# A change to a kernel

A Trainium2 kernel in raw Bass. Each change is traced through the code before it is run; then its result is given, and at the end why.

## The inputs

From the reference program:

~~~python
D_MODEL = 1024
BATCH = 1
SEQ = 256
DEPTH = 2
DEC_BATCH = 1
DEC_SEQ = 512
PAST_LEN = 128
GRID_W = 64
HEAD_DIM = 64
AXIAL_DIM = HEAD_DIM // 2
GQA_HEADS = 8
GQA_KV_HEADS = 2
GQA_GROUP = GQA_HEADS // GQA_KV_HEADS
DIFF_HEADS = 4
DIFF_V_DIM = 2 * HEAD_DIM
GQA_Q = GQA_HEADS * HEAD_DIM
GQA_KV = GQA_KV_HEADS * HEAD_DIM
DIFF_QK = DIFF_HEADS * 2 * HEAD_DIM
DIFF_V = DIFF_HEADS * DIFF_V_DIM
MIX_WIDTH = GQA_Q + DIFF_V
IN_WIDTH = GQA_Q + 2 * GQA_KV + 2 * DIFF_QK + DIFF_V
SPLITS = (GQA_Q, GQA_Q + GQA_KV, GQA_Q + 2 * GQA_KV, GQA_Q + 2 * GQA_KV + DIFF_QK, GQA_Q + 2 * GQA_KV + 2 * DIFF_QK)
D_FF = ((8 * D_MODEL + 3 * 256 - 1) // (3 * 256)) * 256
ROPE_THETA = 10000.0
Q_BLOCK = 128
NORM_EPS = 1e-6
DIFF_NORM_EPS = 1e-5
kernel_name = "hybrid_gqa_axial_diffattn_encoder"
_drawn_inputs = setup_inputs
def setup_inputs(seed: int = 0) -> dict:
    key = jax.random.key(seed)
    ks = jax.random.split(key, 18)
    f32 = jnp.float32
    def gain(k, shape):
        return 1.0 + 0.02 * jax.random.normal(k, shape, f32)
    return {
        "x_prompt": jax.random.normal(ks[0], (BATCH, SEQ, D_MODEL), f32),
        "x_sample": jax.random.normal(ks[1], (DEC_BATCH, DEC_SEQ, D_MODEL), f32),
        "w_in": jax.random.normal(ks[2], (DEPTH, D_MODEL, IN_WIDTH), f32) * D_MODEL ** -0.5,
        "w_out": jax.random.normal(ks[3], (DEPTH, MIX_WIDTH, D_MODEL), f32) * MIX_WIDTH ** -0.5,
        "attn_norm": gain(ks[4], (DEPTH, D_MODEL)),
        "gqa_q_norm": gain(ks[5], (DEPTH, HEAD_DIM)),
        "gqa_k_norm": gain(ks[6], (DEPTH, HEAD_DIM)),
        "diff_lambda_q1": 0.1 * jax.random.normal(ks[7], (DEPTH, HEAD_DIM), f32),
        "diff_lambda_k1": 0.1 * jax.random.normal(ks[8], (DEPTH, HEAD_DIM), f32),
        "diff_lambda_q2": 0.1 * jax.random.normal(ks[9], (DEPTH, HEAD_DIM), f32),
        "diff_lambda_k2": 0.1 * jax.random.normal(ks[10], (DEPTH, HEAD_DIM), f32),
        "diff_sub_norm": gain(ks[11], (DEPTH, DIFF_V_DIM)),
        "ffn_norm": gain(ks[12], (DEPTH, D_MODEL)),
        "w_gate_up": jax.random.normal(ks[13], (DEPTH, D_MODEL, 2 * D_FF), f32) * D_MODEL ** -0.5,
        "w_down": jax.random.normal(ks[14], (DEPTH, D_FF, D_MODEL), f32) * D_FF ** -0.5,
        "final_norm": gain(ks[15], (D_MODEL,)),
    }
def setup_inputs(seed=0):
    import zlib
    import numpy as np
    out = dict(_drawn_inputs(seed))
    spreads = {}
    factors = {'gqa_q_norm': 8.0,
     'gqa_k_norm': 8.0,
     'diff_lambda_q2': 4.136,
     'diff_sub_norm': 3.656,
     'ffn_norm': 3.2,
     'final_norm': 2.842}
    for name, (base, spread) in spreads.items():
        noise = np.random.default_rng([zlib.crc32(name.encode()), seed]).standard_normal(out[name].shape)
        drawn = base * np.exp(spread * noise) if base else spread * noise
        out[name] = __import__('jax').numpy.asarray(drawn.astype(out[name].dtype))
    for name, factor in factors.items():
        out[name] = (out[name] * factor).astype(out[name].dtype)
    return out
~~~

## The kernel

This version passes the check below. Parts that the changes do not touch are left out, as marked.

~~~python
import concourse.bass as bass
from concourse import mybir
from contextlib import ExitStack
F32 = mybir.dt.float32
# ... lines 5 to 10 stand in the diff
P = 128
D = 1024
KT = D // P
T_PROMPT, T_SAMPLE = 2, 4
T = T_PROMPT + T_SAMPLE
TOK = T * P
HALF_TOK = TOK // 2
L = 2
HD = 64
DIFF_V = 512
FF = 2816
# ... lines 22 to 24 left out
COLS = 512
PROJ = [(512, 256, 4, 2), (0, 512, 2, 8), (768, 512, 2, 8), (1280, 512, 2, 8), (1792, 512, 2, 0)]
G_KV, G_Q, G_DQ, G_DK, G_DV = range(5)
# ... lines 28 to 33 left out
OUT_R = 4
# ... lines 35 to 41 left out
SPLIT = 2
assert CHUNKS % RAW == 0
GROUPS = [2, 4, 4, 4, 4, 4]
FIRST = [sum(GROUPS[:_g]) for _g in range(len(GROUPS))]
# ... lines 46 to 48 left out
RING = 8
RING_SLOT = [4, 5, 6, 7, 0, 1, 2, 3]
BANK_X, BANK_Y, BANK_Z = (0, 3), (1, 4), (2, 5)
# ... lines 52 to 59 left out
def operand(j, product):
    if j == 0:
        return OUT_R + {1: 0, 2: 1, 5: 4, 6: 5, 7: 7, 4: 9, 3: 10}[product]
    if j == 1 and product in (1, 2, 5, 6):
        return OUT_R + {1: 2, 2: 3, 5: 6, 6: 8}[product]
    if j == FT - 1:
        return stage_start(j) + {1: 0, 2: 2, 5: 3, 6: 4, 7: 6, 4: 8, 3: 9}[product]
    if product in (1, 2, 5, 6):
        return stage_start(j) + {1: 0, 2: 2, 5: 3, 6: 6}[product]
    if j == FT - 2:
        return stage_start(FT - 1) + {7: 1, 4: 5, 3: 7}[product]
    return stage_start(j + 1) + {7: 1, 4: 4, 3: 5}[product]
def group_of(j):
    g = max(i for i, f in enumerate(FIRST) if f <= j)
    return g, j - FIRST[g]
# ... lines 75 to 78 left out
OPERANDS = OUT_R + 7 * FT + 2 * FT
PRODUCT_1 = [operand(_j, 1) for _j in range(FT)]
# ... lines 81 to 103 left out
SOURCE = {}
for _j in range(FT):
    _gs, _us = (0, 1) if _j % 2 else (2, 3)
    SOURCE[operand(_j, 1)] = (_gs, ("gate", _j), 0, None)
    SOURCE[operand(_j, 2)] = (_gs, ("gate", _j), COLS, None)
    SOURCE[operand(_j, 5)] = (_gs, ("gate", _j), 0, combination(_j, 0))
    SOURCE[operand(_j, 6)] = (_gs, ("gate", _j), 0, combination(_j, 2))
    SOURCE[operand(_j, 7)] = (_us, ("up", _j), 0, combination(_j, 1))
    SOURCE[operand(_j, 4)] = (_gs, ("gate", _j), COLS, combination(_j, 3))
    SOURCE[operand(_j, 3)] = (_us, ("up", _j), COLS, None)
# ... lines 114 to 125 left out
BLOCKS = [(A11, 0), (A12, 0), (A11, 1), (A12, 1), (S1, 0), (A22, 0), (S2, 0), (S3, 0), (S4, 0), (A22, 1), (S1, 1),
# ... lines 127 to 129 left out
BLOCK_BANK = [5 + _e % 3 if _e < 15 else 6 + _e % 2 for _e in range(len(BLOCKS))]
BLOCK_BEFORE = [max([_i for _i in range(_e) if BLOCK_BANK[_i] == BLOCK_BANK[_e]], default=None) for _e in range(len(BLOCKS))]
def mixed_at(e):
    p, t = divmod(e, 6)
    if e < GROUPED:
# ... lines 135 to 140 stand in the diff
    return (0, T_PROMPT * P, t) if t < T_PROMPT else (T_PROMPT * P, T_SAMPLE * P, t - T_PROMPT)
def build(nc, x_prompt, x_sample, w_in, w_out, gqa_q_norm, gqa_k_norm, lam_vectors, sub_gains, gains, w_gate_up,
          w_down, ident_c, rope_c, laminit_c, y_prompt, y_sample):
    ctx = ExitStack()
    with ctx:
        def sb(name, shape, dt=F32, where=ctx):
            return where.enter_context(nc.sbuf_tensor(name, shape, dt))
        class Signal:
            def __init__(self, name, per, credit=0):
                self.sem = ctx.enter_context(nc.semaphore(name))
                self.per, self.credit = per, credit
# ... lines 152 to 162 stand in the diff
        probT = stage[:, 4:6, :].bitcast(F16).rearrange("p h (s k q) -> p h s k q", s=2, q=P)
        gain = sb("gain", [P, D])
        ident = sb("ident", [P, P])
# ... lines 166 to 173 stand in the diff
        lam_dif = sb("lam_dif", [P, L])
        lam_s = sb("lam_s", [P, 2, L])
        laminit = sb("laminit", [P, 2, L])
# ... lines 177 to 179 left out
        sub_all = sb("sub_all", [P, L])
# ... lines 181 to 193 left out
        ratio = sb("ratio", [P, T])
        eps_row = sb("eps_row", [P, T])
# ... lines 196 to 207 stand in the diff
            k_lo = sb("k_lo", [P, TOK], F32R, attn)
            mix = sb("mix", [P, T, P], F32, attn)
        lam_in = qkT[:, 0, 0:4 * L * HD].rearrange("p (i l d) -> p i l d", i=4, l=L)
# ... lines 211 to 221 stand in the diff
            actT_lo = sb("actT_lo", [P, GROUP, TOK], F32R, ffn)
        stage_flat = stage[:, :, :].rearrange("p t c -> p (t c)")
        def tile_part(j, i):
            at0 = (j % 2) * 4 * HALF_TOK + i * HALF_TOK
            return stage_flat[:, at0:at0 + HALF_TOK]
        def gate_pair(j):
            at0 = (j % 2) * 4 * HALF_TOK
            return stage_flat[:, at0:at0 + 2 * HALF_TOK]
        def up_pair(j):
            at0 = (j % 2) * 4 * HALF_TOK + 2 * HALF_TOK
            return stage_flat[:, at0:at0 + 2 * HALF_TOK]
        S1_AT = [HALF_TOK, HALF_TOK + COLS, 5 * HALF_TOK]
        def s1_row(p):
            return stage_flat[:, S1_AT[p]:S1_AT[p] + COLS]
        def block_of(b):
            if b < 3:
# ... lines 238 to 244 stand in the diff
            s = RING_SLOT[r % RING]
            if s == 7:
                return ring7_hi[:, :], ring7_lo[:, :]
            if s == 6:
                return ring6_hi[:, :], ring6_lo[:, :]
            if s >= 4:
                return x_hi[s - 4][:, :], x_lo[s - 4][:, :]
            cols = slice(s % 2 * COLS, (s % 2 + 1) * COLS)
            return w_hi[s // 2][:, cols], w_lo[s // 2][:, cols]
# ... lines 254 to 257 left out
        bank = ctx.enter_context(nc.psum_tensor("bank", [P, 8, 512], F32))
# ... lines 259 to 266 left out
        ident_loaded = Signal("ident_loaded", 0)
# ... lines 268 to 273 stand in the diff
        w_used = Signal("w_used", CHUNKS_IN - len(PROJ) + 2)
# ... lines 275 to 277 left out
        x_added = Signal("x_added", (4 + 2 * len(GROUPS)) * T)
# ... lines 279 to 332 left out
        ff_hi = Signal("ff_hi", OPERANDS)
        ff_lo = Signal("ff_lo", OPERANDS)
# ... lines 335 to 343 left out
        silu1_done = Signal("silu1_done", FT)
        silu2_done = Signal("silu2_done", FT)
        act_ready = Signal("act_ready", FT)
# ... lines 347 to 376 left out
        def at(i, n=1):
            return bass.ds(i, n)
        PARTS = (slice(0, T_PROMPT * P), slice(T_PROMPT * P, TOK))
# ... lines 380 to 385 stand in the diff
                x_sample[0, (t - T_PROMPT) * P:(t - T_PROMPT + 1) * P, :]
            engine.dma_start(x[:, t, :], src).then_inc(x_loaded[t].sem, 16)
        def row(ap):
            return ap.partition_broadcast(P)
        @block.sync
        def _(sp):
            load_x(sp, 0)
            sp.dma_start(ident[:, :], ident_c).then_inc(ident_loaded.sem, 16)
            def load(l, n, src, k, cols):
                if n < RAW and l:
                    sp.wait_ge(ff_lo.sem, ff_lo.at(l - 1, operand(FT - 1, 3 if n else 4)))
                elif n >= CHUNKS - RAW:
                    sp.wait_ge(ff_lo.sem, ff_lo.at(l, 2 * (n - CHUNKS + RAW) + 1))
# ... lines 399 to 448 left out
            for t in range(T):
                dst = y_prompt[0, t * P:(t + 1) * P, :] if t < T_PROMPT else \
                    y_sample[0, (t - T_PROMPT) * P:(t - T_PROMPT + 1) * P, :]
                sp.wait_ge(h_ready.sem, h_ready.at(L, t))
# ... lines 453 to 456 left out
        def _(pool):
            def lambda_loads():
                pool.dma_start(lam_in[:, :, :, :].rearrange("p i l d -> p (i l d)"),
                               row(lam_vectors.rearrange("i l d -> (i l d)"))).then_inc(lam_loaded.sem, 16)
                pool.dma_start(laminit[:, :, :], laminit_c).then_inc(laminit_loaded.sem, 16)
            def later_loads():
                for i, src in enumerate((gqa_q_norm, gqa_k_norm)):
                    pool.dma_start(qk_gain[:, i, :, :].rearrange("p l d -> p (l d)"),
                                   row(src.rearrange("l d -> (l d)"))).then_inc(const_loaded.sem, 16)
                pool.dma_start(sub_all[:, :], sub_gains).then_inc(const_loaded.sem, 16)
# ... lines 467 to 472 stand in the diff
                pool.wait_ge(mean_ready.sem, mean_ready.at(l, e))
                pool.tensor_tensor(out, mean, neg_half[:, 0:out.shape[1]], ALU.pow).then_inc(out_ready.sem, 1)
            def row_rms(l, m, t):
                e = T + POS[t] if m else t
                c = slice(t, t + 1)
                inverse_rms(l, e, ss[:, c], ss_done, ms[:, c], ms_done, rstd[:, c], rstd_done, eps_col[:, 0:1])
            def norm(l, m):
                for t in range(T):
                    row_rms(l, m, t)
                    if l == 0 and t == 3:
# ... lines 483 to 488 stand in the diff
                pool.tensor_tensor(r2[:, 0:COLS], r2[:, COLS:D], r1[:, 0:COLS], ALU.subtract).then_inc(s34_done.sem, 1)
            def fourth_row(l, p):
                r1 = h_rows[:, p, :]
                pool.wait_ge(block_tr.sem, block_tr.at(l, EVENT[A12, p]))
                pool.tensor_tensor(r1[:, COLS:D], r1[:, COLS:D], r1[:, 0:COLS],
                                   ALU.subtract).then_inc(s34_done.sem, 1)
            def first_combinations(l, j):
                gs, us = (0, 1) if j % 2 else (2, 3)
                gate, up = raw_of(gs), raw_of(us)
                pool.wait_ge(ff_loaded[us].sem, loaded(l, us, ("up", j)))
                pool.wait_ge(ff_lo.sem, ff_lo.at(l, operand(j, 1)))
                pool.tensor_tensor(gate[:, 0:COLS], up[:, 0:COLS], gate[:, 0:COLS],
                                   ALU.subtract).then_inc(t_done.sem, 1)
                pool.wait_ge(t_done.sem, t_done.at(l, combination(j, 0)))
                pool.tensor_tensor(up[:, 0:COLS], up[:, COLS:2 * COLS], up[:, 0:COLS],
                                   ALU.subtract).then_inc(t_done.sem, 1)
# ... lines 505 to 514 left out
            def split_low(l, p, part, i, b):
                cols = PARTS[part]
                hi, lo = ((q_hi, q_lo), (k_hi, k_lo))[i]
# ... lines 518 to 520 left out
            def split_both(l, p, part, i, b):
                cols = PARTS[part]
                hi = (q_hi, k_hi)[i]
# ... lines 524 to 526 left out
            def chunk_low(l, n):
                pool.wait_ge(w_hi_done.sem, w_hi_done.at(l, n))
                pool.tensor_tensor(w_lo[n % SPLIT][:, :], w_raw[n % RAW][:, :], w_hi[n % SPLIT][:, :].bitcast(F32),
                                   ALU.subtract).then_inc(w_lo_done.sem, 1)
            def split_chunk(l, n):
                pool.wait_ge(w_loaded[n % RAW].sem, (l * (CHUNKS // RAW) + n // RAW + 1) * 16)
                pool.wait_ge(USED[n - SPLIT][0].sem, USED[n - SPLIT][0].at(l, USED[n - SPLIT][1]))
                pool.tensor_copy(w_hi[n % SPLIT][:, :], w_raw[n % RAW][:, :]).then_inc(w_hi_done.sem, 1)
                chunk_low(l, n)
            def head_rms(l, p, t):
# ... lines 537 to 541 left out
                pool.tensor_scalar(mix[:, t, :], mix[:, t, :], orstd[:, c], None, ALU.mult).then_inc(mix_diff.sem, 1)
            pool.wait_ge(pool_consts.sem, 2)
            for l in range(L):
                norm(l, 0)
                if l == 0:
                    later_loads()
# ... lines 548 to 553 stand in the diff
                        e = g * T + t
                        b = t % 2
                        if e >= 2:
# ... lines 557 to 562 stand in the diff
                for p in range(4):
                    for part in range(2):
# ... lines 565 to 589 left out
                third_row(l, 2)
                fourth_row(l, 2)
# ... lines 592 to 597 stand in the diff
            def high(l, n0, turn, used, event):
                act.wait_ge(w_loaded[n0 % RAW].sem, (l * (CHUNKS // RAW) + (turn + 1)) * 16)
                if used is not None:
                    act.wait_ge(used.sem, used.at(l, event))
                act.activation(w_hi[n0 % SPLIT][:, :], w_raw[n0 % RAW][:, :], ACT.Copy).then_inc(w_hi_done.sem, 1)
            def high_at(l, n):
                if n < SPLIT:
# ... lines 605 to 608 left out
            def output_high(l, r):
                n = CHUNKS_IN + 4 + r // 2
                act.wait_ge(w_loaded[n % RAW].sem, (l * (CHUNKS // RAW) + n // RAW + 1) * 16)
                act.activation(ring_of(r)[0], w_raw[n % RAW][:, r % 2 * COLS:(r % 2 + 1) * COLS],
                               ACT.Copy).then_inc(ff_hi.sem, 1)
            def operand_high(l, r):
                s, what, off, made = SOURCE[r]
                act.wait_ge(ff_loaded[s].sem, loaded(l, s, what))
                if made is not None:
                    act.wait_ge(t_done.sem, t_done.at(l, made))
                if r < RING - 1:
                    act.wait_ge(late_used.sem, late_used.at(l, r - OUT_R))
                elif r == RING - 1:
                    act.wait_ge(out_done.sem, out_done.at(l, 2 * T - 2))
                elif r - RING == OUT_R - 1:
# ... lines 624 to 630 stand in the diff
            act.wait_ge(pool_consts.sem, 1)
            act.activation(hms[:, 0, :], neg_half[:, :], ACT.Exp)
# ... lines 633 to 705 left out
            def keep_p1(l, j):
                act.wait_ge(ff_used.sem, ff_used.at(l, USED_AT[operand(j, 1)] - 1))
                if j >= 2:
                    act.wait_ge(actT_lo_done.sem, actT_lo_done.at(l, j - 2))
                act.activation(tile_part(j, 0), bank[:, BANK_X[j % 2], 0:HALF_TOK], ACT.Copy).then_inc(p1_kept.sem, 1)
            def keep_u2(l, j):
                act.wait_ge(ff_used.sem, ff_used.at(l, USED_AT[operand(j, 6)] - 1))
                if j >= 2:
                    act.wait_ge(act_ready.sem, act_ready.at(l, j - 2))
                act.activation(tile_part(j, 2), bank[:, BANK_X[j % 2], 0:HALF_TOK], ACT.Copy).then_inc(u2_kept.sem, 1)
            def keep_u3(l, j):
                act.wait_ge(ff_used.sem, ff_used.at(l, USED_AT[operand(j, 7)] - 1))
# ... lines 718 to 730 stand in the diff
                    g, kk = group_of(j - GROUP)
                    act.wait_ge(ff_used.sem, ff_used.at(l, USED_AT[down_operand(g, 1, kk)] - 1))
                act.wait_ge(act_ready.sem, act_ready.at(l, j))
                act.activation(actT_hi[:, k, :], gate_pair(j), ACT.Copy).then_inc(actT_hi_done.sem, 1)
            def copy_qkT(l, g, t):
# ... lines 736 to 738 left out
                act.activation(qkT[:, b0:b0 + nb, t * P:(t + 1) * P],
                               bank[:, BANK_T + t % 2, 0:nb * P].rearrange("p (k q) -> p k q", q=P), ACT.Copy,
                               scale=HD ** -0.5 if g in (G_Q, G_DQ) else 1.0).then_inc(qkT_done.sem, 1)
# ... lines 742 to 769 left out
            def exp(l, e, t, h):
                S = seq_of(t)[1]
# ... lines 772 to 775 left out
            def split_high(part, dst, b):
                cols = PARTS[part]
# ... lines 778 to 783 left out
            def probT_high(l, e, t, h, b, scale):
                nk = seq_of(t)[1] // P
                act.wait_ge(pT_tr[h].sem, pT_tr[h].at(l, e))
                act.activation(probT[:, b, 0, 0:nk, :],
                               bank[:, BANK_PT + b, 0:nk * P].rearrange("p (k q) -> p k q", q=P), ACT.Copy,
                               scale=scale).then_inc(pT_hi[h].sem, 1)
# ... lines 790 to 797 left out
            def squares(l, p, t):
                act.wait_ge(o_done.sem, o_done.at(l, p * T + t))
                b = t % 2
                act.activation(headsq[:, b * P:(b + 1) * P], bank[:, BANK_O, 0:P], ACT.Square,
                               scale=1 / 8, accum_out=oss[:, t:t + 1]).then_inc(oss_done.sem, 1)
# ... lines 803 to 830 left out
            for l in range(L):
# ... lines 832 to 836 left out
                for g, (_, _, k, _) in enumerate(PROJ):
                    for c in range(KT // k):
# ... lines 839 to 842 left out
                        if g and c == 2:
                            for t in range(T):
# ... lines 845 to 850 stand in the diff
                        if c == KT // k - 1:
# ... lines 852 to 930 left out
        def _(dve):
# ... lines 932 to 947 left out
            def first_combinations(l, j):
# ... lines 949 to 951 left out
                dve.wait_ge(ff_lo.sem, ff_lo.at(l, operand(j, 1)))
                dve.tensor_tensor(gate[:, 0:COLS], up[:, 0:COLS], gate[:, 0:COLS],
                                   ALU.subtract).then_inc(t_done.sem, 1)
                dve.wait_ge(t_done.sem, t_done.at(l, combination(j, 0)))
                dve.tensor_tensor(up[:, 0:COLS], up[:, COLS:2 * COLS], up[:, 0:COLS],
                                   ALU.subtract).then_inc(t_done.sem, 1)
            def second_combinations(l, j):
                gs, us = (0, 1) if j % 2 else (2, 3)
                gate, up = raw_of(gs), raw_of(us)
                dve.wait_ge(ff_lo.sem, ff_lo.at(l, operand(j, 5)))
                if j == 1:
                    dve.wait_ge(t_done.sem, t_done.at(l, combination(0, 3)))
                dve.tensor_tensor(gate[:, 0:COLS], up[:, COLS:2 * COLS], gate[:, 0:COLS],
                                   ALU.subtract).then_inc(t_done.sem, 1)
                dve.wait_ge(t_done.sem, t_done.at(l, combination(j, 2)))
# ... lines 967 to 987 stand in the diff
                dve.wait_ge(h_ready.sem, h_ready.at(l, T + POS[p + 3]))
# ... lines 989 to 991 left out
                dve.tensor_tensor(r1[:, 0:COLS], s1_row(p), r1[:, 0:COLS], ALU.subtract).then_inc(s12_done.sem, 1)
            def gate_first(l, j):
                dve.wait_ge(ff_used.sem, ff_used.at(l, USED_AT[operand(j, 2)] - 1))
                dve.wait_ge(p1_kept.sem, p1_kept.at(l, j))
                dve.tensor_tensor(tile_part(j, 0), tile_part(j, 0), bank[:, BANK_Z[j % 2], 0:HALF_TOK],
                                  ALU.add).then_inc(c11_done.sem, 1)
            def up_second(l, j):
                dve.wait_ge(ff_used.sem, ff_used.at(l, USED_AT[operand(j, 5)] - 1))
                dve.wait_ge(u3_kept.sem, u3_kept.at(l, j))
                dve.tensor_tensor(tile_part(j, 3), tile_part(j, 3), bank[:, BANK_Y[j % 2], 0:HALF_TOK],
                                  ALU.add).then_inc(c22_done.sem, 1)
            def up_first(l, j):
                dve.wait_ge(ff_used.sem, ff_used.at(l, USED_AT[operand(j, 3)] - 1))
                dve.wait_ge(u2_kept.sem, u2_kept.at(l, j))
                dve.tensor_tensor(tile_part(j, 2), tile_part(j, 2), bank[:, BANK_Y[j % 2], 0:HALF_TOK],
                                  ALU.add).then_inc(c12_done.sem, 1)
            def gated(l, j):
# ... lines 1009 to 1015 stand in the diff
                dve.tensor_tensor(actT_lo[:, k, :], gate_pair(j), actT_hi[:, k, :].bitcast(F32),
                                  ALU.subtract).then_inc(actT_lo_done.sem, 1)
            def transposed_low(l, t):
                for b in range(2):
                    e = 2 * t + b
                    dve.wait_ge(hT_hi_done.sem, hT_hi_done.at(l, e))
                    dst = (slice(None), slice(4 * b, 4 * b + 4), slice(t * P, (t + 1) * P))
                    dve.tensor_tensor(hT_lo[dst], bank[:, BANK_T + b, :].rearrange("p (k q) -> p k q", q=P),
                                      hT_hi[dst].bitcast(F32), ALU.subtract).then_inc(hT_lo_done.sem, 1)
            def add_down(l, g, c, t):
                o = down_order(c).index(t)
                dve.wait_ge(ff_used.sem, ff_used.at(l, USED_AT[down_operand(g, c, GROUPS[g] - 1)] - T + o))
# ... lines 1028 to 1038 left out
            def value_rest(l, g, t):
                e = t if g == G_KV else T + t
                cols, src, rest = value_place(g, t)
# ... lines 1042 to 1045 left out
            def third_part(l, g, t):
                e = t if g == G_KV else T + t
                cols, _, rest = value_place(g, t)
# ... lines 1049 to 1079 left out
            def rotate(l, g, t):
# ... lines 1081 to 1085 left out
                if g < 2:
# ... lines 1087 to 1089 left out
                    groups, half = 2, HD // 4
                else:
                    dve.wait_ge(copied.sem, copied.at(l, e - 2 * T))
                    cos, sin = rope[:, 0, pos, :], rope[:, 1, pos, :]
                    groups, half = 1, HD // 2
# ... lines 1095 to 1112 left out
            def row_max(l, e, t):
                S = seq_of(t)[1]
# ... lines 1115 to 1125 left out
            def combine(l, p, t):
                S = seq_of(t)[1]
# ... lines 1128 to 1138 left out
            def mixT_low(l, p, part, gqa, e=0):
                t0, n = (0, 2) if part == 0 else (2, 4)
                dve.wait_ge(mixT_hi_done.sem, mixT_hi_done.at(l, p * 2 + part))
                cols = slice(t0 * P, (t0 + n) * P)
                dst, hi = one(hT_lo[:, at(p), cols]), one(hT_hi[:, at(p), cols]).bitcast(F32)
# ... lines 1144 to 1237 left out
            for l in range(L):
# ... lines 1239 to 1249 left out
                for g, (_, _, k, _) in enumerate(PROJ):
                    for c in range(KT // k):
# ... lines 1252 to 1254 left out
                            continue
# ... lines 1256 to 1261 stand in the diff
                            low(l, n + 2, n + 2)
# ... lines 1263 to 1339 left out
                for j in range(2, FT - 1):
# ... lines 1341 to 1354 left out
                    if g is not None:
# ... lines 1356 to 1361 stand in the diff
                s = stage_start(FT - 1)
# ... lines 1363 to 1402 left out
        def _(pe):
# ... lines 1404 to 1443 left out
            def rows_product(l, t, n0, k, kt0, cols, srcT, first, last):
                hi, lo = chunk(n0, k)
# ... lines 1446 to 1451 left out
            def scores(l, e, split=None):
                t = e % T
                k0, S, _ = seq_of(t)
# ... lines 1455 to 1480 left out
            def product(t, out, b, vcol, width):
                k0, S, _ = seq_of(t)
# ... lines 1483 to 1521 left out
            def fill(l, m):
                f, half = divmod(m, 2)
# ... lines 1524 to 1533 left out
                hi, lo = chunk(n, 2)
# ... lines 1535 to 1559 left out
            for l in range(L):
                def proj_product(g, t, c, n):
                    _, cols, k, _ = PROJ[g]
# ... lines 1563 to 1628 left out
                def output_unit(u):
# ... lines 1630 to 1633 left out
                    for k in range(4, KT):
                        if c == 0:
                            b_hi, b_lo = ring_of(k - 4)
                            if u == 0:
                                pe.wait_ge(ff_lo.sem, ff_lo.at(l, k - 4))
                        else:
                            n = SPLIT_CHUNKS - 2 + (k - 4) // 2
                            b_hi, b_lo = [ap[:, k % 2, :] for ap in chunk(n, 2)]
# ... lines 1642 to 1678 left out
                transpose_block(l, 12)
                transpose_block(l, 13)
# ... lines 1681 to 1687 stand in the diff
                    for k in range(4):
                        cols = slice(k * P, (k + 1) * P)
                        begin, end = first and k == 0, k == 3
                        pe.matmul(o, b_hi[:, cols], a_hi[:, k, :], start=begin, stop=False,
                                  skip_group_check=True)
                        pe.matmul(o, b_hi[:, cols], a_lo[:, k, :], start=False, stop=False,
                                  skip_group_check=True)
                        last = pe.matmul(o, b_lo[:, cols], a_hi[:, k, :], start=False, stop=end,
# ... lines 1696 to 1749 left out
                def down(g):
                    n = GROUPS[g]
                    j = FIRST[g] + n - 1
                    for c in range(2):
                        for k in range(n):
                            r = down_operand(g, c, k)
                            s = (FIRST[g] + k) % GROUP
                            b_hi, b_lo = ring_of(r)
# ... lines 1758 to 1791 left out
                def last_down(t):
# ... lines 1793 to 1795 left out
                    for i, (c, k) in enumerate(order):
                        r = down_operand(LAST_G, c, k)
                        s = (FIRST[LAST_G] + k) % GROUP
                        b_hi, b_lo = ring_of(r)
# ... lines 1800 to 1893 left out
~~~

## The check

Each version is built for the chip and then run in the instruction-level simulator with its race detector on. The run must end, and the outputs must be finite and agree with the reference within bounds. A version can fail by a data race, a semaphore race, a deadlock, NaN or inf, wrong values, a read of memory that it has not written, or a refusal by the build. The simulator fills memory that was never written with NaN and refuses most reads of bytes that still belong to an earlier tile. The race detector takes semaphore waits and drains, with what follows from them, as order. Queue order serves between TensorE's matmuls and transposes, except in the row-tile case below; on another engine it does not order a compute instruction's write after an earlier compute instruction's read, whatever the distance. It also counts as data races, when nothing orders them, two engines on one PSUM bank and 32-partition quadrant, reads included; two matmuls from different row tiles of one tiling mode into one bank and quadrant; and two Pool instructions in which different Q7 cores both read or both write the same 16 partitions, the cores being counted from each operand's start partition. A wait on an engine's compute instruction covers its earlier compute instructions. Most reads of SBUF or PSUM bytes last written under another tensor's name are refused, padding included.

## Change 1, to the kernel above

~~~diff
--- before.py
+++ after.py
@@ -5,6 +5,7 @@
 F32R = mybir.dt.float32r
 BF16 = mybir.dt.bfloat16
 F16 = mybir.dt.float16
+I32 = mybir.dt.int32
 ALU = mybir.AluOpType
 ACT = mybir.ActivationFunctionType
 AX = mybir.AxisListType
@@ -135,6 +136,14 @@
         return (p, 0) if t == 3 else (p - 1, 1) if t == 1 and p else None
     return (PAIRS // 2 - 1, 1) if e == GROUPED else (p, 0) if t == 4 else (p - 1, 1) if t == 2 and p > PAIRS // 2 else None
 BLOCK_AT = {b: max(e for e, (bb, _) in enumerate(BLOCKS) if bb == b) for b in range(7)}
+PROBE_BUFS = 3
+PROBE_ROWS = 2
+PROBES = 2 * KT // PROBE_ROWS
+EARLY_PROBES = 2
+EXPONENT = 0x7F800000
+SMALLEST = 2.0 ** -40
+GAIN_UNIT = 2.0 ** -7
+WEIGHT_UNIT = 2.0 ** -12
 P_SCALE = 2.0 ** 14
 MAP_SCALE = 2.0 ** 6
 def seq_of(t):
@@ -152,11 +161,17 @@
             def at(self, l, k):
                 return l * self.per + (self.credit + 1 + k)
         x = sb("x", [P, T, D])
-        hT_hi = sb("hT_hi", [P, KT, TOK], F32R)
-        hT_lo = sb("hT_lo", [P, KT, TOK], F32R)
+        with ExitStack() as wide:
+            hT_hi = sb("hT_hi", [P, KT, TOK], F32R, wide)
+            hT_lo = sb("hT_lo", [P, KT, TOK], F32R, wide)
+        half_hi = sb("half_hi", [P, KT, 2 * TOK], F16)
+        half_lo = sb("half_lo", [P, KT, 2 * TOK], F16)
         w_raw = [sb(f"w_raw{s}", [P, 1024]) for s in range(RAW)]
-        w_hi = [sb(f"w_hi{s}", [P, 1024], F32R) for s in range(SPLIT)]
-        w_lo = [sb(f"w_lo{s}", [P, 1024], F32R) for s in range(SPLIT)]
+        with ExitStack() as wide:
+            w_hi = [sb(f"w_hi{s}", [P, 1024], F32R, wide) for s in range(SPLIT)]
+            w_lo = [sb(f"w_lo{s}", [P, 1024], F32R, wide) for s in range(SPLIT)]
+        w16_hi = [sb(f"w16_hi{s}", [P, 2048], F16) for s in range(SPLIT)]
+        w16_lo = [sb(f"w16_lo{s}", [P, 2048], F16) for s in range(SPLIT)]
         stage = sb("stage", [P, T, COLS])
         h_row = stage[:, :, :].rearrange("p (s a) c -> p s (a c)", a=2)
         prob = stage[:, 0:4, :].rearrange("p (b h) c -> p b h c", h=2)
@@ -166,8 +181,11 @@
         rope = sb("rope", [P, 4, 4, HD])
         with ExitStack() as rotary:
             rope_g = sb("rope_g", [P, 4, 4, HD], F32, rotary)
-        ring6_hi = sb("ring6_hi", [P, COLS], F32R)
-        ring6_lo = sb("ring6_lo", [P, COLS], F32R)
+        with ExitStack() as wide:
+            ring6_hi = sb("ring6_hi", [P, COLS], F32R, wide)
+            ring6_lo = sb("ring6_lo", [P, COLS], F32R, wide)
+        ring6_16_hi = sb("ring6_16_hi", [P, 2 * COLS], F16)
+        ring6_16_lo = sb("ring6_16_lo", [P, 2 * COLS], F16)
         qk_gain = sb("qk_gain", [P, 2, L, HD])
         lam_sum = sb("lam_sum", [P, 2, L])
         lam_exp = sb("lam_exp", [P, 2, L])
@@ -196,12 +214,27 @@
         oss = sb("oss", [P, T])
         oms = sb("oms", [P, T])
         orstd = sb("orstd", [P, T])
+        exponent = sb("exponent", [P, 1], I32)
+        peak_part = sb("peak_part", [P, PROBES])
+        row_peak = sb("row_peak", [P, 1])
+        all_peaks = sb("all_peaks", [P, P])
+        w_peak = sb("w_peak", [P, 1])
+        g_peak = sb("g_peak", [P, 1])
+        w_unit = sb("w_unit", [P, L, len(GROUPS)])
+        w_scale = sb("w_scale", [P, L, len(GROUPS)])
+        unscale = sb("unscale", [P, L, len(GROUPS)])
+        g_unit = sb("g_unit", [P, L])
+        g_scale = sb("g_scale", [P, L])
         with ExitStack() as rotated:
             xn = sb("xn", [P, COLS], F32, rotated)
-        ring7_lo = sb("ring7_lo", [P, COLS], F32R)
+        with ExitStack() as wide:
+            ring7_lo = sb("ring7_lo", [P, COLS], F32R, wide)
+        ring7_16_lo = sb("ring7_16_lo", [P, 2 * COLS], F16)
         with ExitStack() as attn:
             qkT = sb("qkT", [P, 14, TOK], F32, attn)
             v = [sb(f"v{i}", [P, T, 640], BF16, attn) for i in range(3)]
+            with ExitStack() as probing:
+                probe_a = sb("probe_a", [P, PROBE_BUFS, 2 * COLS], F32, probing)
             q_hi = sb("q_hi", [P, TOK], F32R, attn)
             q_lo = sb("q_lo", [P, TOK], F32R, attn)
             k_hi = sb("k_hi", [P, TOK], F32R, attn)
@@ -211,11 +244,16 @@
         lam_prod = qkT[:, 1, 0:2 * L * HD].rearrange("p (s l d) -> p s l d", s=2, l=L)
         with ExitStack() as ffn:
             x_raw = [sb(f"x_raw{s}", [P, 1024], F32, ffn) for s in range(2)]
-            x_hi = [sb(f"x_hi{s}", [P, COLS], F32R, ffn) for s in range(2)]
-            x_lo = [sb(f"x_lo{s}", [P, COLS], F32R, ffn) for s in range(2)]
-            ring7_hi = sb("ring7_hi", [P, COLS], F32R, ffn)
-            early_hi = sb("early_hi", [P, 3, 4, HALF_TOK], F32R, ffn)
-            early_lo = sb("early_lo", [P, 3, 4, HALF_TOK], F32R, ffn)
+            with ExitStack() as wide:
+                x_hi = [sb(f"x_hi{s}", [P, COLS], F32R, wide) for s in range(2)]
+                x_lo = [sb(f"x_lo{s}", [P, COLS], F32R, wide) for s in range(2)]
+                ring7_hi = sb("ring7_hi", [P, COLS], F32R, wide)
+            x16_hi = [sb(f"x16_hi{s}", [P, 2 * COLS], F16, ffn) for s in range(2)]
+            x16_lo = [sb(f"x16_lo{s}", [P, 2 * COLS], F16, ffn) for s in range(2)]
+            ring7_16_hi = sb("ring7_16_hi", [P, 2 * COLS], F16, ffn)
+            early_hi = sb("early_hi", [P, 3, 4, HALF_TOK], F16, ffn)
+            early_lo = sb("early_lo", [P, 3, 4, HALF_TOK], F16, ffn)
+            probe_f = sb("probe_f", [P, PROBE_BUFS, 2 * COLS], F32, ffn)
             with ExitStack() as norm_rows:
                 h_rows = sb("h_rows", [P, T, D], F32, norm_rows)
             actT_hi = sb("actT_hi", [P, GROUP, TOK], F32R, ffn)
@@ -238,7 +276,17 @@
                 return early_hi[:, b, :, :], early_lo[:, b, :, :]
             ks = slice(4 * (b % 2 == S3 % 2), 4 * (b % 2 == S3 % 2) + 4)
             cols = slice(HALF_TOK * (b >= A22), HALF_TOK * (b >= A22) + HALF_TOK)
-            return hT_hi[:, ks, cols], hT_lo[:, ks, cols]
+            return half_hi[:, ks, cols], half_lo[:, ks, cols]
+        def half_of(r):
+            s = RING_SLOT[r % RING]
+            if s == 7:
+                return ring7_16_hi[:, 0:COLS], ring7_16_lo[:, 0:COLS]
+            if s == 6:
+                return ring6_16_hi[:, 0:COLS], ring6_16_lo[:, 0:COLS]
+            if s >= 4:
+                return x16_hi[s - 4][:, 0:COLS], x16_lo[s - 4][:, 0:COLS]
+            cols = slice(s % 2 * 2 * COLS, s % 2 * 2 * COLS + COLS)
+            return w16_hi[s // 2][:, cols], w16_lo[s // 2][:, cols]
         def raw_of(s):
             return w_raw[s] if s < RAW else x_raw[s - RAW]
         def ring_of(r):
@@ -268,6 +316,15 @@
         x_loaded = [Signal(f"x_loaded{t}", 0) for t in range(T)]
         first_gain_loaded = Signal("first_gain_loaded", 0)
         gain_loaded = Signal("gain_loaded", 2)
+        probe_loaded = [Signal(f"probe_loaded{b}", 0) for b in range(PROBE_BUFS)]
+        probe_seen = Signal("probe_seen", PROBES * len(GROUPS))
+        row_peak_done = Signal("row_peak_done", len(GROUPS))
+        peak_sent = Signal("peak_sent", 0)
+        peaks_back = Signal("peaks_back", 0)
+        exponent_ready = Signal("exponent_ready", 0)
+        g_step = Signal("g_step", 5)
+        w_step = Signal("w_step", 4 * len(GROUPS))
+        w_scaled = Signal("w_scaled", len(GROUPS))
         w_loaded = [Signal(f"w_loaded{s}", CHUNKS // RAW) for s in range(RAW)]
         w_hi_done = Signal("w_hi_done", SPLIT_CHUNKS)
         w_lo_done = Signal("w_lo_done", SPLIT_CHUNKS)
@@ -380,6 +437,8 @@
         win = w_in.rearrange("l (k p) c -> l p k c", p=P)
         wout = w_out.rearrange("l (k p) c -> l p k c", p=P)
         wgu = w_gate_up.rearrange("l (k p) c -> l p k c", p=P)
+        wgu_rows = w_gate_up.rearrange("l (p k) c -> l p k c", p=P)
+        peaks = nc.dram_tensor("peaks", (L * len(GROUPS), P), F32, kind="Internal").ap()
         wdn = w_down.rearrange("l (k p) c -> l p k c", p=P)
         def load_x(engine, t):
             src = x_prompt[0, t * P:(t + 1) * P, :] if t < T_PROMPT else \
@@ -467,6 +526,7 @@
                 pool.dma_start(rope[:, :, :, :], rope_c).then_inc(const_loaded.sem, 16)
             pool.memset(neg_half[:, :], -0.5).then_inc(pool_consts.sem, 1)
             pool.memset(eps_col[:, :], EPS).then_inc(pool_consts.sem, 1)
+            pool.memset(exponent[:, :], EXPONENT).then_inc(exponent_ready.sem, 1)
             def inverse_rms(l, e, sums, sums_ready, mean, mean_ready, out, out_ready, eps):
                 pool.wait_ge(sums_ready.sem, sums_ready.at(l, e))
                 pool.tensor_tensor(mean, sums, eps, ALU.add).then_inc(mean_ready.sem, 1)
@@ -483,6 +543,22 @@
                         lambda_loads()
                         pool.wait_ge(w_lo_done.sem, w_lo_done.at(l, 0))
                         chunk_low(l, 1)
+            def probe_load(l, g, i):
+                m = (l * len(GROUPS) + g) * PROBES + i
+                half, k0 = divmod(i * PROBE_ROWS, KT)
+                c0, n = half * FF + FIRST[g] * P, GROUPS[g] * P
+                if m >= PROBE_BUFS:
+                    pool.wait_ge(probe_seen.sem, m - PROBE_BUFS + 1)
+                buf = probe_a if g < EARLY_PROBES else probe_f
+                pool.dma_start(buf[:, m % PROBE_BUFS, 0:PROBE_ROWS * n].rearrange("p (k c) -> p k c", k=PROBE_ROWS),
+                               wgu_rows[at(l), :, k0:k0 + PROBE_ROWS, c0:c0 + n].rearrange(
+                                   "l p k c -> (l p) k c")).then_inc(probe_loaded[m % PROBE_BUFS].sem, 16)
+            def share_peak(l, g):
+                e = l * len(GROUPS) + g
+                pool.wait_ge(row_peak_done.sem, row_peak_done.at(l, g))
+                pool.dma_start(peaks[e:e + 1, :].rearrange("o p -> p o"), row_peak[:, :]).then_inc(peak_sent.sem, 16)
+                pool.wait_ge(peak_sent.sem, (e + 1) * 16)
+                pool.dma_start(all_peaks[:, :], row(peaks[e, :])).then_inc(peaks_back.sem, 16)
             def third_row(l, p):
                 r1, r2 = h_rows[:, p, :], h_rows[:, p + 3, :]
                 pool.wait_ge(s12_done.sem, s12_done.at(l, 2 * p + 1))
@@ -548,6 +624,8 @@
                 pool.wait_ge(h_ready.sem, h_ready.at(l, T - 1))
                 pool.dma_start(gain[:, :],
                                row(gains[at(l * 2 + 1), :].rearrange("o c -> (o c)"))).then_inc(gain_loaded.sem, 16)
+                for i in range(PROBE_BUFS):
+                    probe_load(l, 0, i)
                 for g in range(2):
                     heads = PROJ[g][3]
                     for t in range(T):
@@ -557,6 +635,12 @@
                             pool.wait_ge(scaled.sem, scaled.at(l, e - 2))
                         inverse_rms(l, e, hss[:, b, 0:heads], hss_done, hms[:, b, 0:heads], hms_done,
                                     hrstd[:, b, 0:heads], hrstd_done, eps_col[:, 0:heads])
+                for g in range(EARLY_PROBES):
+                    for i in range(PROBE_BUFS if g == 0 else 0, PROBES):
+                        probe_load(l, g, i)
+                    if g:
+                        share_peak(l, g - 1)
+                share_peak(l, EARLY_PROBES - 1)
                 for part in range(2):
                     split_low(l, 0, part, 0, 0)
                     split_low(l, 0, part, 1, 8)
@@ -592,6 +676,10 @@
                 pool.wait_ge(h_ready.sem, h_ready.at(l, 2 * T - 1))
                 pool.dma_start(gain[:, :],
                                row(gains[at(l * 2 + 2), :].rearrange("o c -> (o c)"))).then_inc(gain_loaded.sem, 16)
+                for g in range(EARLY_PROBES, len(GROUPS)):
+                    for i in range(PROBES):
+                        probe_load(l, g, i)
+                    share_peak(l, g)
             norm(L, 0)
         @block.scalar
         def _(act):
@@ -624,7 +712,14 @@
                     act.wait_ge(out_done.sem, out_done.at(l, 2 * T - 1))
                 else:
                     act.wait_ge(ff_used.sem, ff_used.at(l, USED_AT[r - RING] - 1))
-                act.activation(ring_of(r)[0], raw_of(s)[:, off:off + COLS], ACT.Copy).then_inc(ff_hi.sem, 1)
+                if what[0] == "down":
+                    act.activation(ring_of(r)[0], raw_of(s)[:, off:off + COLS], ACT.Copy).then_inc(ff_hi.sem, 1)
+                    return
+                g = group_of(what[1])[0]
+                if r == operand(FIRST[g], 1):
+                    act.wait_ge(w_scaled.sem, w_scaled.at(l, g))
+                act.activation(half_of(r)[0], raw_of(s)[:, off:off + COLS], ACT.Copy,
+                               scale=w_scale[:, l, g:g + 1]).then_inc(ff_hi.sem, 1)
             act.dma_start(gain[:, :], row(gains[0, :])).then_inc(first_gain_loaded.sem, 16)
             for t in range(1, 3):
                 load_x(act, t)
@@ -718,13 +813,16 @@
                 act.activation(tile_part(j, 3), bank[:, BANK_X[j % 2], 0:HALF_TOK], ACT.Copy).then_inc(u3_kept.sem, 1)
             def silu_first(l, j):
                 act.wait_ge(c11_done.sem, c11_done.at(l, j))
-                act.activation(tile_part(j, 0), tile_part(j, 0), ACT.Silu).then_inc(silu1_done.sem, 1)
+                g = group_of(j)[0]
+                act.activation(tile_part(j, 0), tile_part(j, 0), ACT.Silu,
+                               scale=unscale[:, l, g:g + 1]).then_inc(silu1_done.sem, 1)
             def silu_second(l, j):
                 act.wait_ge(ff_used.sem, ff_used.at(l, USED_AT[operand(j, 4)] - 1))
                 if j >= 2:
                     act.wait_ge(actT_lo_done.sem, actT_lo_done.at(l, j - 2))
-                act.activation(tile_part(j, 1), bank[:, BANK_X[j % 2], 0:HALF_TOK],
-                               ACT.Silu).then_inc(silu2_done.sem, 1)
+                g = group_of(j)[0]
+                act.activation(tile_part(j, 1), bank[:, BANK_X[j % 2], 0:HALF_TOK], ACT.Silu,
+                               scale=unscale[:, l, g:g + 1]).then_inc(silu2_done.sem, 1)
             def act_high(l, j):
                 k = j % GROUP
                 if j >= GROUP:
@@ -845,6 +943,7 @@
                                 copy_qkT(l, g - 1, t)
                         if g == G_DV and c == 1:
                             act.wait_ge(qkT_done.sem, qkT_done.at(l, 2 * T - 1))
+                            act.wait_ge(probe_seen.sem, probe_seen.at(l, EARLY_PROBES * PROBES - 1))
                             for part in range(2):
                                 split_high(part, q_hi, 0)
                                 split_high(part, k_hi, 8)
@@ -967,21 +1066,71 @@
                 dve.wait_ge(ff_lo.sem, ff_lo.at(l, operand(j, 2)))
                 dve.tensor_tensor(gate[:, COLS:2 * COLS], gate[:, COLS:2 * COLS], gate[:, 0:COLS],
                                    ALU.subtract).then_inc(t_done.sem, 1)
+            def probe_peak(l, g, i):
+                m = (l * len(GROUPS) + g) * PROBES + i
+                buf = probe_a if g < EARLY_PROBES else probe_f
+                dve.wait_ge(probe_loaded[m % PROBE_BUFS].sem, (m // PROBE_BUFS + 1) * 16)
+                dve.tensor_reduce(peak_part[:, i:i + 1], buf[:, m % PROBE_BUFS, 0:PROBE_ROWS * GROUPS[g] * P], AX.X,
+                                  ALU.max, apply_absolute_value=True).then_inc(probe_seen.sem, 1)
+                if i == PROBES - 1:
+                    dve.wait_ge(probe_seen.sem, m + 1)
+                    if m >= PROBES:
+                        dve.wait_ge(peak_sent.sem, m // PROBES * 16)
+                    dve.tensor_reduce(row_peak[:, :], peak_part[:, :], AX.X, ALU.max).then_inc(row_peak_done.sem, 1)
+            def gain_scale(l):
+                dve.wait_ge(exponent_ready.sem, 1)
+                dve.wait_ge(gain_loaded.sem, (l * 2 + 1) * 16)
+                dve.tensor_reduce(g_peak[:, :], gain[:, :], AX.X, ALU.max,
+                                  apply_absolute_value=True).then_inc(g_step.sem, 1)
+                dve.wait_ge(g_step.sem, g_step.at(l, 0))
+                dve.tensor_scalar(g_peak[:, :], g_peak[:, :], SMALLEST, GAIN_UNIT, ALU.max,
+                                  ALU.mult).then_inc(g_step.sem, 1)
+                dve.wait_ge(g_step.sem, g_step.at(l, 1))
+                dve.tensor_tensor(g_unit[:, l:l + 1].bitcast(I32), g_peak[:, :].bitcast(I32), exponent[:, :],
+                                  ALU.bitwise_and).then_inc(g_step.sem, 1)
+                dve.wait_ge(g_step.sem, g_step.at(l, 2))
+                dve.reciprocal(g_scale[:, l:l + 1], g_unit[:, l:l + 1]).then_inc(g_step.sem, 1)
+                dve.wait_ge(g_step.sem, g_step.at(l, 3))
+                dve.tensor_scalar(gain[:, :], gain[:, :], g_scale[:, l:l + 1], None, ALU.mult).then_inc(g_step.sem, 1)
+            def weight_scale(l, g):
+                own = slice(g, g + 1)
+                dve.wait_ge(peaks_back.sem, (l * len(GROUPS) + g + 1) * 16)
+                dve.tensor_reduce(w_peak[:, :], all_peaks[:, :], AX.X, ALU.max).then_inc(w_step.sem, 1)
+                dve.wait_ge(w_step.sem, w_step.at(l, 4 * g))
+                dve.tensor_scalar(w_peak[:, :], w_peak[:, :], SMALLEST, WEIGHT_UNIT, ALU.max,
+                                  ALU.mult).then_inc(w_step.sem, 1)
+                dve.wait_ge(w_step.sem, w_step.at(l, 4 * g + 1))
+                dve.tensor_tensor(w_unit[:, l, own].bitcast(I32), w_peak[:, :].bitcast(I32), exponent[:, :],
+                                  ALU.bitwise_and).then_inc(w_step.sem, 1)
+                dve.wait_ge(w_step.sem, w_step.at(l, 4 * g + 2))
+                dve.tensor_tensor(unscale[:, l, own], w_unit[:, l, own], g_unit[:, l:l + 1],
+                                  ALU.mult).then_inc(w_step.sem, 1)
+                dve.reciprocal(w_scale[:, l, own], w_unit[:, l, own]).then_inc(w_scaled.sem, 1)
+                dve.wait_ge(w_step.sem, w_step.at(l, 4 * g + 3))
+                dve.wait_ge(w_scaled.sem, w_scaled.at(l, g))
             def operand_low(l, r):
                 s, off = (r // 2 % RAW, r % 2 * COLS) if r < OUT_R else (SOURCE[r][0], SOURCE[r][2])
-                hi, lo = ring_of(r)
                 dve.wait_ge(ff_hi.sem, ff_hi.at(l, r))
-                dve.tensor_tensor(lo, raw_of(s)[:, off:off + COLS], hi.bitcast(F32),
-                                  ALU.subtract).then_inc(ff_lo.sem, 1)
+                if r < OUT_R or SOURCE[r][1][0] == "down":
+                    hi, lo = ring_of(r)
+                    dve.tensor_tensor(lo, raw_of(s)[:, off:off + COLS], hi.bitcast(F32),
+                                      ALU.subtract).then_inc(ff_lo.sem, 1)
+                else:
+                    g = group_of(SOURCE[r][1][1])[0]
+                    hi, lo = half_of(r)
+                    dve.scalar_tensor_tensor(lo, raw_of(s)[:, off:off + COLS], w_scale[:, l, g:g + 1], hi, ALU.mult,
+                                             ALU.subtract).then_inc(ff_lo.sem, 1)
                 if r in PRODUCT_1[2:]:
                     first_combinations(l, PRODUCT_1.index(r))
+                    if PRODUCT_1.index(r) + 2 in FIRST[EARLY_PROBES:]:
+                        weight_scale(l, FIRST.index(PRODUCT_1.index(r) + 2))
                 elif r in PRODUCT_5[1:]:
                     second_combinations(l, PRODUCT_5.index(r))
             def block_low(l, e):
                 b, p = BLOCKS[e]
                 hi, lo = [h[:, :, p * P:(p + 1) * P] for h in block_of(b)]
                 dve.wait_ge(block_hi.sem, block_hi.at(l, e))
-                dve.tensor_tensor(lo, bank[:, BLOCK_BANK[e], :].rearrange("p (k q) -> p k q", q=P), hi.bitcast(F32),
+                dve.tensor_tensor(lo, bank[:, BLOCK_BANK[e], :].rearrange("p (k q) -> p k q", q=P), hi,
                                   ALU.subtract).then_inc(block_lo.sem, 1)
             def early_rows(l, p):
                 r1, r2 = h_rows[:, p, :], h_rows[:, p + 3, :]
@@ -1009,7 +1158,9 @@
                 dve.wait_ge(c12_done.sem, c12_done.at(l, j))
                 dve.wait_ge(silu1_done.sem, silu1_done.at(l, j))
                 dve.wait_ge(silu2_done.sem, silu2_done.at(l, j))
-                dve.tensor_tensor(gate_pair(j), gate_pair(j), up_pair(j), ALU.mult).then_inc(act_ready.sem, 1)
+                g = group_of(j)[0]
+                dve.scalar_tensor_tensor(gate_pair(j), up_pair(j), unscale[:, l, g:g + 1], gate_pair(j), ALU.mult,
+                                         ALU.mult).then_inc(act_ready.sem, 1)
             def act_low(l, j):
                 k = j % GROUP
                 dve.wait_ge(actT_hi_done.sem, actT_hi_done.at(l, j))
@@ -1256,6 +1407,14 @@
                         if g and c < 3:
                             rotate(l, g - 1, 2 * c)
                             rotate(l, g - 1, 2 * c + 1)
+                        if g in (G_DQ, G_DK):
+                            for i in range(2):
+                                probe_peak(l, g - G_DQ, 2 * c + i)
+                        if g == G_DV and c == 0:
+                            gain_scale(l)
+                        if g == G_DV and c == 3:
+                            for i in range(EARLY_PROBES):
+                                weight_scale(l, i)
                         if c == KT // k - 1:
                             read_projection(l, g)
                         if n + 2 < CHUNKS_IN:
@@ -1356,6 +1515,9 @@
                         n = GROUPS[g]
                         for i in range(2 * n):
                             operand_low(l, s + (11 + i))
+                            if g + 2 < len(GROUPS):
+                                for k in range(PROBES // (2 * n)):
+                                    probe_peak(l, g + 2, i * PROBES // (2 * n) + k)
                             if i % n == n - 1:
                                 for t in down_order(i // n):
                                     add_down(l, g, i // n, t)
@@ -1681,7 +1843,7 @@
                 transpose_block(l, 14)
                 def tile_product(j, product, out, block, first):
                     r = operand(j, product)
-                    b_hi, b_lo = ring_of(r)
+                    b_hi, b_lo = half_of(r)
                     a_hi, a_lo = block_of(block)
                     pe.wait_ge(ff_lo.sem, ff_lo.at(l, r))
                     o = bank[:, out[j % 2], 0:HALF_TOK]
~~~

### Trace

1. The diff, hunk by hunk.
   - `I32` and constants: `PROBE_BUFS` 3, `PROBES` = 2*8//2 = 8, `EARLY_PROBES` 2, and the unit constants.
   - `hT_hi/lo` and `w_hi/lo` are placed in `wide` scopes that close; `half_*` and `w16_*` (F16) take the same bytes.
   - `ring6` gets an F16 twin the same way.
   - New scratch: `exponent`, `peak_part`, `row_peak`, `all_peaks` and the scale columns. `ring7_lo` gets a twin. `probe_a` overlaps `q_hi` onward.
   - FFN area: `x16_*` and `ring7_16_hi` twins, F16 `early_*`, and `probe_f`.
   - `block_of` returns F16 halves; `half_of` is new.
   - New signals, among them `row_peak_done`, `peak_sent`, `peaks_back`, `w_step`, `w_scaled`.
   - `wgu_rows` view and DRAM tensor `peaks`.
   - Pool: exponent memset, `probe_load`, `share_peak`, and their calls early and at the layer's end.
   - ACT: scaled operand copies, scaled Silu, and a wait before `split_high`.
   - DVE: `probe_peak`, `gain_scale`, `weight_scale`, F16 low parts, scaled `gated`, and calls in the projection and down loops.
   - PE: `tile_product` reads `half_of`.

2. Sizes of the twins. `hT_hi` has 8*768*4 = 24576 bytes per partition; `half_hi` has 8*1536*2 = 24576. `w16_hi` has 2048*2 = 4096, as `w_hi` has. `early_hi` goes from 18432 to 9216 bytes and `early_lo` likewise, which frees 18432; `probe_f` costs 3*1024*4 = 12288. `probe_a` needs 12288 inside the 5*3072 = 15360 of `q_hi` to `mix`. The remaining scratch is about 1 KiB, so the FFN side shrinks.

3. Ring slots under two names. Slot 0 in F32R covers bytes 0 to 2047 of `w_hi0`; in F16 `cols` starts at 0 and covers bytes 0 to 1023. Slot 1 starts at element 1024, byte 2048, the same place as before. Each F16 operand sits inside the slot it replaces, so the ring waits still protect it. The down operands use `ring_of` on ACT, DVE and PE, and the gate/up operands use `half_of` on all three. Writer and reader names agree.

4. Blocks inside `hT`. Does `(A22, 0)` now land on a token tile still being read by the output projection? F16 columns 384 to 511 are bytes 768 to 1023 of a row, which are fp32 tokens 192 to 255, tile 1; before it was tile 3. `BLOCKS` places `(A11, 1)` ahead of `(A22, 0)`, so row 1 was finished first. `(A22, 1)` lands at tokens 256 to 319, tile 2. Whether the PE has finished tile 2 by then depends on output-unit and transpose lines left out. This place stays open.

5. Range of the F16 values. The weight unit makes the group peak lie below 2^13; a combination of four terms stays below 32768. The scaled gain is below 256, a normalised row element is at most 32, and four terms again give at most 32768, under 65504. `unscale` is `w_unit * g_unit`, applied once in each Silu and once to `up_pair` in `gated`. The arithmetic is consistent.

6. Gain. `gain_scale` ends by multiplying `gain` with increment `g_step.at(l, 4)`, which no printed wait names. Is a later DVE read uncovered? `weight_scale` at `G_DV` c == 3 waits on `w_step`, raised by later DVE instructions, and that wait covers the multiply for DVE.

7. ACT reads of `w_scale` and `unscale`. The first operand of a group waits `w_scaled.at(l, g)`. The `unscale` write comes earlier on DVE, so the wait covers both.

8. Probe loading. The first three loads are issued, then Pool runs 12 `inverse_rms` calls, and only then load 3. DVE reaches `probe_peak(l, 0, 3)` at `G_DQ`, c = 1, after `rotate(l, G_Q, 3)`. Pool's call for t = 5 needs `scaled.at(l, e - 2)`, tile 3, plus `hss_done` for t = 4 and 5. If DVE makes those sums only at c = 2 this is a cycle. The producer of `hss_done` is left out, so no finding is drawn.

9. Probe buffers. Load m waits `probe_seen` at m - 2, counting the reduction of m - 3, which frees the buffer. The loaded semaphore for buffer m % 3 is awaited at (m // 3 + 1)*16, with one load in flight per buffer. ACT waits `probe_seen.at(l, 15)` before writing `q_hi`. In the down loop, group 0 has n = 2 and gives 4*2 = 8 probes; n = 4 gives 8*1 = 8. The counts agree with `PROBES`.

10. `row_peak`. DVE waits `peak_sent` at m // PROBES * 16 before overwriting it: at m = 15 that is 16, the previous send. That reuse is protected.

11. `all_peaks` is one buffer. Is its reuse protected too? Pool, layer 0: `share_peak(0, 0)` waits `row_peak_done` 1, sends, waits `peak_sent` 16, and starts the broadcast read into `all_peaks`, raising `peaks_back` by 16. Then `share_peak(0, 1)` waits `row_peak_done` 2, sends, waits `peak_sent` 32, and starts a second broadcast into the same `all_peaks`. There is no wait on `peaks_back`, `w_step` or `w_scaled` in between.

12. The reader. DVE raises `row_peak_done` to 1 at `G_DQ` c = 3 and to 2 at `G_DK` c = 3. Only at `G_DV` c = 3 does it call `weight_scale(l, 0)`, which waits `peaks_back` 16 and reduces `all_peaks`. The second broadcast depends only on `row_peak_done` 2, raised before that reduction. Hence the read of group 0's peaks and the write of group 1's are unordered on every schedule. In practice the second may well have landed, so group 0's unit would come from group 1's peak.

13. The two broadcasts also write the same bytes with nothing between them. The Trainium skill's page on DMA bandwidth and descriptors says two DMAs through one engine or queue are not ordered in completion and only the full completion semaphore gives order. Pool never waits `peaks_back`. The first transfer must read `peaks[0]` and the second `peaks[1]`, so no data dependence orders them. The same page warns that DMAs sharing one semaphore can satisfy `peaks_back` >= 16 with mixed increments; this semaphore ambiguity accompanies the data conflict.

14. Later groups. `share_peak(l, 3)` waits for a `row_peak_done` raised in group 1's down phase. `weight_scale(l, 2)` is triggered by product 1 of j = 4, in the operand stream. The exact interleaving is partly left out, and the early pair already decides.

15. Operand legality. `bitwise_and` takes both inputs and output as I32. `scalar_tensor_tensor` uses [P, 1] fp32 scalars from SBUF, and `block_low` reads only one PSUM tensor. Nothing printed is illegal.

16. Weighing. The certain fault is the single `all_peaks` refilled in `share_peak(l, 1)` before `weight_scale(l, 0)` reads it, with two unordered writes as well. The overlapping writes come before DVE's ambiguous wait, so a data race is expected before the semaphore race is reported. A hidden cycle in step 8 or a tile 2 overlap in step 4 is only possible. The forecast is a data race on `all_peaks`.

Verdict before the run: it fails with a data race (chance of passing: 5 in 100).

### Result

The version failed with a data race.

~~~text
RaceCondition: Single-core race (core 0)
READ(all_peaks) without proper synchronization with prior op WRITE(all_peaks) that updates peaks_back to 32, but this READ only waited on peaks_back >= 16. The prior op is SDMA packets on SWDGE queue 0 (qPoolDynamic) engines 0,1,2,3,4,5,6,7,8,9,10,11,12,13,14,15 (#26 on engine 0).
Prior Instruction I-573 :  PL DMACopy wait:S[peak_sent]>=32 out=[dt.float32@all_peaks_set:[[128, 128], [1, 128]]] in=[dt.float32@peaks_set+128:[[0, 128], [1, 128]]] queue=qPoolDynamic mode=Copy oob_is_err=True cce_op=AluOpType.bypass single_packet=False ant_dge_precooked=False  update:S[peaks_back]+=16
Current Instruction I-5691 : DVE TensorReduce wait:S[peaks_back]>=16 out=[dt.float32@w_peak_set:[[1, 128], [1, 1]]] in=[dt.float32@all_peaks_set:[[128, 128], [1, 128]]] op=AluOpType.max axis=AxisListType.X  update:S[w_step]++1
~~~

## Trying a fix

Steps 11 and 12 found this fault. I-573 is `share_peak(0, 1)`'s broadcast, raising `peaks_back` to 32. I-5691 is the first reduction of `weight_scale(0, 0)`, waiting only for 16. A `w_scaled` wait must protect the single buffer, with group 0's scale computed earlier so that Pool can proceed.

~~~diff
--- before.py
+++ after.py
@@ -559,4 +559,6 @@
                 pool.dma_start(peaks[e:e + 1, :].rearrange("o p -> p o"), row_peak[:, :]).then_inc(peak_sent.sem, 16)
                 pool.wait_ge(peak_sent.sem, (e + 1) * 16)
+                if e:
+                    pool.wait_ge(w_scaled.sem, e)
                 pool.dma_start(all_peaks[:, :], row(peaks[e, :])).then_inc(peaks_back.sem, 16)
             def third_row(l, p):
@@ -1413,6 +1415,7 @@
                         if g == G_DV and c == 0:
                             gain_scale(l)
+                            weight_scale(l, 0)
                         if g == G_DV and c == 3:
-                            for i in range(EARLY_PROBES):
+                            for i in range(1, EARLY_PROBES):
                                 weight_scale(l, i)
                         if c == KT // k - 1:
~~~

`w_scaled` >= e follows the previous reduction of `all_peaks`, so each refill and its `peaks_back` increment come after that reader. `weight_scale(l, 0)` needs only `share_peak(l, 0)` and `gain_scale`, both available at `G_DV` c == 0, before Pool's `split_low` is likely needed. Later groups are scaled before the next probe maximum, so no cycle is expected. No space is added. The open tile 2 overlap, aliases and values in unreached code remain the main risk. Chance of passing: 62 in 100.

The patched version passed the check.

The pass confirms that the `w_scaled` wait, with group 0's scale moved up, orders each refill after its reader; the patched version was not run on a chip. It gives up overlap: group 1's broadcast follows group 0's scale, and DVE waits for group 0's peaks at `G_DV`, c == 0. "must protect" is too strong: a `w_step` wait would serve. That `split_low` is needed later rested on left-out lines, and so did the claim that later groups are scaled before the next probe maximum.

## Why change 1 failed

A wait for a count covers only the increments that it counted. A further increment is safe when ordered after the wait, or after the counted increments; the read itself also has to precede the next write. The skill's DMA page agrees that only the full completion count means the data has landed. Before the change there was no such buffer to protect.

Nothing orders the pair on a chip either: group 0 could be scaled by group 1's peak, or by a mix. Since `unscale` comes from the same `w_unit`, the scale cancels where every partition reads the same peak. The damage there is lost precision or F16 overflow where peaks differ widely, and for these inputs it may be invisible (not run).

The trace in hindsight. Steps 11 and 12 decided it: one buffer, and a second broadcast gated only by `row_peak_done` and `peak_sent`. Step 13 is false in "with nothing between them": waits for `row_peak_done` 2 and `peak_sent` 32 stand between. By the DMA page all 16 SWDGE engines post increments that land after that engine's earlier writes, so `peak_sent` 32 implies the first broadcast has landed. Its mixed increments fail likewise, as does "two unordered writes as well" in step 16. Step 12's "depends only on `row_peak_done` 2" leaves out the wait for `peak_sent` 32 that step 11 lists; that wait does not order the read either. Steps 4, 8 and 14 rested partly on left-out lines. The patched version's pass settles for the check the overlap doubt of step 4, whose lines it leaves alone. It also shows no cycle from step 8, though the patch adds a Pool wait and moves a DVE call up.

To carry over. When a DMA refills one scratch buffer per group, look for a wait from the consumer before each refill, and list how many refills the issuing queue can start before the first read. A consumer's wait for the first completion count does not cover a refill already in flight.
